# A change to a kernel

A Trainium2 kernel in Tile. Each change is traced through the code before it is run; then its result is given, and at the end why.

## The inputs

From the reference program:

~~~python
D_MODEL = 1024
BATCH = 1
SEQ = 1024
DEPTH = 2
GRID_W = 64
CTX_LEN = 256
BRANCH = 256
MIX_WIDTH = 4 * BRANCH
CONV_K = 3
ATT_HEADS = 4
ATT_KV_HEADS = 2
HEAD_DIM = 64
ROPE_THETA = 10000.0
Q_BLOCK = 128
HG_HEADS = 4
HG_DK = BRANCH // HG_HEADS
HG_DV = BRANCH // HG_HEADS
HG_CHUNK = 64
FN_GROUPS = 4
FN_DIM = BRANCH // FN_GROUPS
EPS = 1e-6
IN_SPLITS = (256, 256, 256, 256,
             256, 128, 128, 256,
             256, 256, 256, 256, 256,
             256, 256)
IN_COLS = 3584
DEPTH_2 = 1
N_ATTN_HEADS = 16
QK_NOPE_DIM = 64
QK_ROPE_DIM = 32
V_HEAD_DIM = 64
Q_LORA_RANK = 384
KV_LORA_RANK = 256
ATTN_SCALE = (QK_NOPE_DIM + QK_ROPE_DIM) ** -0.5
N_SSD_HEADS = 16
SSD_HEAD_DIM = 64
SSD_GROUPS = 2
HEADS_PER_GROUP = N_SSD_HEADS // SSD_GROUPS
SSD_STATE = 128
SSD_CONV = 5
SSD_CHUNK = 128
D_INNER = N_SSD_HEADS * SSD_HEAD_DIM
GN = SSD_GROUPS * SSD_STATE
XBC_WIDTH = D_INNER + 2 * GN
ATTN_WIDTH = N_ATTN_HEADS * V_HEAD_DIM
D_FF = 2816
FFN_CONV = 3
def setup_inputs(seed=0):
    out = dict(first_inputs(seed))
    for name, value in second_inputs(seed + 1).items():
        if name != "x":
            out[name + "_2"] = value
    return out
def setup_inputs(seed=0):
    import zlib
    import numpy as np
    out = dict(_drawn_inputs(seed))
    spreads = {}
    factors = {'ctx': 8.0,
     'c_ctx': 6.066,
     'q_norm_g': 8.0,
     'k_norm_g': 8.0,
     'hgrn_lb': 5.538,
     'hgrn_norm_g': 3.657,
     'ctx_2': 3.024,
     'q_norm_2': 8.0,
     'ssd_conv_b_2': 5.704,
     'ssd_d_2': 7.409,
     'ffn_conv_b_2': 8.0}
    for name, (base, spread) in spreads.items():
        noise = np.random.default_rng([zlib.crc32(name.encode()), seed]).standard_normal(out[name].shape)
        drawn = base * np.exp(spread * noise) if base else spread * noise
        out[name] = __import__('jax').numpy.asarray(drawn.astype(out[name].dtype))
    for name, factor in factors.items():
        out[name] = (out[name] * factor).astype(out[name].dtype)
    return out
~~~

## The kernel

This version passes the check below. Parts that the changes do not touch are left out, as marked.

~~~python
from contextlib import ExitStack
from itertools import chain, cycle
import numpy as np
import concourse.bacc as bacc
import concourse.bass as bass
import concourse.tile as tile
from concourse import mybir
from concourse.bass_utils import run_bass_kernel_spmd
F32 = mybir.dt.float32
F32R = mybir.dt.float32r
I32 = mybir.dt.int32
U32 = mybir.dt.uint32
# ... lines 13 to 15 left out
PSUM = bass.MemoryType.PSUM
DRAM = bass.MemoryType.DRAM
P = 128
T = 1024
TC = 256
TA = T + TC
D = 1024
EPS = 1e-6
LAT = ((0, 512), (512, 512))
CTX = ((T, TC),)
ALL = LAT + CTX
# ... lines 27 to 30 left out
IN_TILES = ("q0 q1 k0 v0 hq0 hq1 ff0 ff1 fb0 fb1 hi0 hi1 fu0 fu1 cc0 cv0 cz0 cb0 cc1 cv1 cz1 cb1 "
            "az0 az1 hz0 hz1 fz0 fz1").split()
IN2_COLS = dict(cq=0, ckv=384, z=672, xs=1696, B=2720, C=2976)
IN2_TILES = ("cq0 cq1 cq2 ckv0 ckv1 kd0 B0 B1 C0 C1 xs0 xs1 xs2 xs3 xs4 xs5 xs6 xs7 z0 z1 z2 z3 z4 z5 z6 z7").split()
# ... lines 35 to 41 left out
                    ("a_log", 1), ("dt_bias", 1)):
        VEC[name] = (at, n)
        at += n
    return at
NVEC = _vec_layout()
def f32(t):
    return t.bitcast(F32)
EB, EH, EL, LOG, TAIL, MX, LAG = 3, 3, 3, (), 2, 4, 1
NP = 2
MM = 0.213
# ... lines 52 to 57 stand in the diff
HO_ORDER = 0, 1, 2, 3, 6, 7, 4, 5
MO = 5, 36
MO_ORDER = [8, 0, 9, 1, 10, 2, 11, 3, 12, 4, 13, 5, 14, 6, 15, 7]
ENG_C = lambda k: (k.V,)
ENG_L = lambda k: (k.V,)
SW = 6.0, 0.4, 1.2, 1.5, 2.0
HG_WAIT = 14.0, 1.0, 3.0, 2.0, 2.0, 3.0
class Kern:
    def __init__(self, tc, ctx):
        self.tc = tc
        self.nc = nc = tc.nc
        self.V, self.G, self.S, self.PE = nc.vector, nc.gpsimd, nc.scalar, nc.tensor
        self.const = ctx.enter_context(tc.tile_pool(name="const", bufs=1))
        self.tp = ctx.enter_context(tc.tile_pool(name="tp", bufs=2))
        self.dram = ctx.enter_context(tc.tile_pool(name="dr", bufs=1, space=DRAM))
        self.ps = ctx.enter_context(tc.tile_pool(name="ps", bufs=2, space=PSUM))
# ... lines 74 to 77 left out
        self.lane, self.owed = iter(()), 0.0
# ... lines 79 to 81 left out
    def setup(self, io):
        V, G, S = self.V, self.G, self.S
# ... lines 84 to 95 left out
        for b in range(2):
            t = self.const.tile([P, 8, 4], F32R, name=f"act{b}")
            for s in range(2):
                a = act[:, 2 * b + s, :].rearrange("p (k o) -> p k o", o=1)
                S.activation(t[:, :, s:s + 1], a, AF.Copy)
                V.tensor_tensor(t[:, :, 2 + s:3 + s], a, f32(t)[:, :, s:s + 1], op=ALU.subtract)
            self.act.append(t)
# ... lines 103 to 109 left out
    def load(self, out, in_):
        self.nc.sync.dma_start(out=out, in_=in_)
    def store(self, out, in_):
        self.nc.sync.dma_start(out=out, in_=in_)
    def psum(self, tag="mm", shape=(P, 512), bufs=None):
        bufs = bufs or {"mm": 3, "t": 3, "o": 2}[tag]
        return self.ps.tile(list(shape), F32, tag=tag, name=tag, bufs=bufs)
    def tmp(self, tag, shape=(P, 512), dt=F32, bufs=2):
        bufs = {"sp": 3, "acc": 1}.get(tag, bufs)
        return self.tp.tile(list(shape), dt, tag=tag, name=tag, bufs=bufs)
    def ctmp(self, pool, tag, shape, bufs):
        return pool.tile(list(shape), F32, tag=tag, name=tag, bufs=bufs)
# ... lines 122 to 125 left out
    def held(self, pool, tag, n):
        return pool.tile([P, n], F32, tag=f"{tag}_{n}", name=tag, bufs=1 if n == TC else 2)
    def evac(self, out, in_, scale=None):
        self.flip ^= 1
        if self.flip:
            self.S.activation(out, in_, AF.Copy, scale=1.0 if scale is None else scale)
# ... lines 132 to 135 left out
    def fill(self, n):
        self.calls += 1
        return next(self.filler, 0.0) if n and self.calls % n == 0 else 0.0
    def dense(self, us):
        self.owed += us
        while self.owed > 0:
            step = next(self.lane, us)
# ... lines 143 to 146 left out
    def dense_to(self, out, names):
        while not all(x in out for x in names.split()):
            next(self.lane)
            self.owed = 0.0
    def weights(self, ap, n, width=P, subs=None, raws=None):
        out = []
        for a in range(0, n, WTILE):
            m = min(WTILE, n - a)
            raw = (raws or self.wp).tile([P, WTILE], F32, tag="wr", name="wr", bufs=14 if raws else 3)[:, :m]
            hi = self.wp.tile([P, WTILE], F32R, tag="wh", name="wh", bufs=6)[:, :m]
            lo = self.wp.tile([P, WTILE], F32R, tag="wl", name="wl", bufs=6)[:, :m]
            self.load(raw, ap[:, a:a + m])
            self.S.activation(hi, raw, AF.Copy)
            (next(subs) if subs else self.G).tensor_tensor(lo, raw, f32(hi), op=ALU.subtract)
            out += [(hi[:, k:k + width], lo[:, k:k + width]) for k in range(0, m, width)]
        return out
    def mm3(self, out, terms):
        n, i = 3 * len(terms), 0
        for (ah, al), (bh, bl) in terms:
            for a, b in ((ah, bh), (ah, bl), (al, bh)):
                self.PE.matmul(out, a, b, start=i == 0, stop=i == n - 1)
                i += 1
    def rsqrt(self, v, n, tag="rs"):
        V = self.V
        i = self.tmp(tag + "i", (P, 32), I32)
# ... lines 172 to 174 left out
        for it in range(3):
            t = self.tmp(tag + "t", (P, 32))
            V.tensor_tensor(t[:, :n], y, y, op=ALU.mult)
            V.scalar_tensor_tensor(t[:, :n], t[:, :n], -0.5, v, op0=ALU.mult, op1=ALU.mult)
            z = self.tmp(tag + "y", (P, 32))
# ... lines 180 to 182 left out
    def rstd(self, sq, n, count, heads=1):
        s = self.psum("t")
        self.rstd_sum(s, sq, n, heads)
# ... lines 186 to 194 left out
    def rstd_spread(self, r, n, heads):
        nt = n // P
# ... lines 197 to 206 left out
    def split(self, hi, lo, x):
        self.S.activation(hi, x, AF.Copy)
        self.V.tensor_tensor(lo, x, f32(hi), op=ALU.subtract)
    def modulation(self, w, act, bias, tiles, out, subs=None, raws=None):
        V, PE = self.V, self.PE
        subs = subs or cycle((V,))
        for j in tiles:
            row = self.psum()[0:4]
            for c in range(4):
                parts = self.weights(w[j // 4, c], 1024, 512, subs, raws)
# ... lines 217 to 233 left out
        self.V.scalar_tensor_tensor(out, scale, 1.0, gb, op0=ALU.add, op1=ALU.mult)
        return out
    def sumsq(self, tiles, n, engine=None):
# ... lines 237 to 256 left out
    def project(self, ws, x, k_tiles, blocks, uses, fill=2, order=None):
        wks = [self.weights(w, k_tiles * P) for w in ws]
        for t0, n in blocks:
# ... lines 260 to 262 left out
            for wk, use in zip(wks, uses):
                ps = self.psum()[:, :n]
# ... lines 265 to 274 left out
    def run_all(self, lane):
        for _ in lane:
            pass
    def silu2(self, out, x, t):
        self.S.activation(t, x, AF.Tanh, scale=0.5)
        self.V.scalar_tensor_tensor(out, t, 1.0, x, op0=ALU.add, op1=ALU.mult)
# ... lines 281 to 286 left out
    def hybrid_in(self, x, layer, w_in, need_ctx, names, out):
        names = names.split()
        while names:
            now = names[:2] if names[0] == "fu0" else names[:1]
            names = names[len(now):]
            blocks = ALL if need_ctx or now[0][:2] in ("k0", "v0", "ff", "fb", "hi") else LAT
# ... lines 293 to 299 left out
    def hybrid_conv_in(self, pool, x, layer, w_in, need_ctx, y):
        V, G, S = self.V, self.G, self.S
        blocks = ALL if need_ctx else LAT
# ... lines 303 to 326 left out
    def gqa_heads(self, pool, src, n, gain):
        V, S = self.V, self.S
# ... lines 329 to 332 left out
        for t0, m in ALL:
# ... lines 334 to 340 left out
        for t0, m in ALL:
# ... lines 342 to 346 left out
            if t0 < T:
                rope = self.ctmp(pool, "rope", (P, 2, 512), 1)
# ... lines 349 to 356 left out
        V = self.V
# ... lines 358 to 364 left out
        V.tensor_reduce(r, m, axis=AX.X, op=ALU.min)
# ... lines 366 to 369 left out
    def weigh(self, pool, out, keys, n, scores, v, beside, pieces):
        V, G, S, PE = self.V, self.G, self.S, self.PE
        o = self.psum("o")[:, :n]
        es, waiting, sent = [], [], []
# ... lines 374 to 378 left out
        done = 0
        for i, j in enumerate(keys):
# ... lines 381 to 390 left out
            waiting.append((v(j), hi, lo))
# ... lines 392 to 399 left out
        for _ in beside or ():
# ... lines 401 to 405 left out
    def weigh_end(self):
# ... lines 407 to 410 left out
        V, S, PE = self.V, self.S, self.PE
        n = o.shape[1]
        nq = n // P
# ... lines 414 to 427 left out
        V, G, S = self.V, self.G, self.S
# ... lines 429 to 439 left out
        V, S = self.V, self.S
# ... lines 441 to 455 left out
    def gqa_queries(self, pool, src, layer, n):
        V, S = self.V, self.S
        x = self.gqa_heads(pool, src, n, self.qg[:, layer:layer + 1])
        qs = []
# ... lines 460 to 466 left out
    def gqa(self, pool, layer, src, need_ctx, y):
        n = TA if need_ctx else T
        self.small = "t"
        kd = self.dram.tile([P, TA], F32, name=f"kr_{layer}")
        self.store(kd, self.gqa_heads(pool, src["k0"], TA, self.vec("k_norm_g", layer, 1)))
        vt = self.gqa_values(pool, src["v0"])
        ks, qs = {}, {}
# ... lines 474 to 484 left out
        def weigh(i, t0, m, h, b, beside, pieces):
            def scores(j):
                s = self.psum("t")[:, :m]
                cs = slice(j * P, (j + 1) * P)
# ... lines 489 to 491 left out
            keys = range(TA // P) if t0 < T else range(T // P, TA // P)
# ... lines 493 to 512 left out
        V, S = self.V, self.S
# ... lines 514 to 527 left out
        V.tensor_tensor(self.lb_diff, self.log_1mlb, self.log_lb, op=ALU.subtract)
    def hgrn_gates(self, pool, src, layer, d, c):
        V, S = self.V, self.S
# ... lines 531 to 534 left out
        S.activation(e, e, AF.Exp, scale=-1.0)
        S.activation(e, e, AF.Ln, bias=1.0)
        V.scalar_tensor_tensor(lf, x, 0.0, e, op0=ALU.min, op1=ALU.subtract)
        V.tensor_tensor(k, lf, x, op=ALU.subtract)
# ... lines 539 to 541 left out
        S.activation(e, lf, AF.Abs, bias=self.lb_diff[:, d, c:c + 1])
        S.activation(k, k, AF.Exp, bias=self.log_1mlb[:, d, c:c + 1])
        S.activation(e, e, AF.Exp, scale=-1.0)
        S.activation(e, e, AF.Ln, bias=1.0)
        V.tensor_scalar(lf, lf, self.log_1mlb[:, d, c:c + 1], self.log_lb[:, d, c:c + 1], op0=ALU.add, op1=ALU.max)
        V.tensor_tensor(lf, lf, e, op=ALU.add)
        return lf, k
    def hgrn(self, pool, layer, src, need_ctx, y):
        V, G, S, PE = self.V, self.G, self.S, self.PE
# ... lines 551 to 565 left out
        for c in range(2):
# ... lines 567 to 575 left out
            keys, cums, ends = [], [], []
            for d, nm in ((0, "ff"), (1, "fb")):
# ... lines 578 to 596 left out
                for (t0, n), kt in zip(ALL, kts):
                    self.dense(HG_WAIT[1])
                    t = self.psum("t")
                    for j in range(n // P):
                        cs, ks = slice(j * P, (j + 1) * P), slice(t0 + j * P, t0 + (j + 1) * P)
# ... lines 602 to 620 left out
    def hgrn_block(self, pool, layer, c, t0, n, src, vt, state, mask, cum, key, y):
        V, G, S, PE = self.V, self.G, self.S, self.PE
# ... lines 623 to 631 left out
        def operands(lv):
# ... lines 633 to 642 left out
            qv, kv = halves(qh, b), halves(kh, b)
# ... lines 644 to 655 left out
        for lv in range(len(HG_LEVELS) + 1):
# ... lines 657 to 660 left out
            for h in range(2):
                r = slice(64 * h, 64 * h + 64)
                s = self.psum("t")
                for j in range(m):
                    cs = slice(j * P, (j + 1) * P)
# ... lines 666 to 672 left out
        qd = []
# ... lines 674 to 680 left out
        for j in range(m):
            cs = slice(j * P, (j + 1) * P)
# ... lines 683 to 689 left out
        sq = temp()
        S.activation(sq, os_, AF.Square, scale=0.5)
# ... lines 692 to 699 left out
    def fourier(self, pool, src, t0, n, chan, alt, pos, y):
        V, G, S, PE = self.V, self.G, self.S, self.PE
# ... lines 702 to 716 left out
        nt = nh // P
# ... lines 718 to 733 left out
        for c in range(2):
            cs = slice(c * P, (c + 1) * P)
# ... lines 736 to 764 left out
    def hybrid_out(self, pool, layer, y, src, w_out, h_old, gate, t0, n, beside):
        V, G, S = self.V, self.G, self.S
        s = int(t0 >= T)
        hs, ls = {}, {}
# ... lines 769 to 806 left out
    def hybrid_mix(self, layer, io, x, need_ctx, inputs, close_x):
        def pool_of(name, side="left"):
            return self.tc.tile_pool(name=f"{name}{layer}", bufs=1, side=side, reuse_waits="tile")
        w = io["w_in"][layer]
        y = [self.dram.tile([P, TA], F32, name=f"y{layer}_{k}") for k in range(8)]
        src = {}
# ... lines 813 to 845 left out
    def first_block(self, io):
        tc, V = self.tc, self.V
        def pool_x(name):
            ctx = ExitStack()
            return ctx.enter_context(tc.tile_pool(name=name, bufs=1, side="right", reuse_waits="tile")), ctx
# ... lines 851 to 855 left out
        def inputs():
            with tc.tile_pool(name="start", bufs=6, side="left", reuse_waits="tile") as sp:
                first = self.modulation(io["w_mod"][0], self.act[0], self.vec("b_mod", 0, 24), (8, 12, 0, 4), mod[0],
                                        cycle((V, self.G, V)), sp)
                def load(t0, n):
                    s = int(t0 >= T)
                    out = []
                    for k in range(8):
                        out.append(sp.tile([P, n], F32, name=f"h{t0}_{k}", bufs=1))
                        self.load(out[-1], h[s][k * P:(k + 1) * P, t0 - s * T:t0 - s * T + n])
                    return out
                next(first)
                next(first)
                next(first)
                tiles = load(*LAT[0])
                sums = self.sumsq(tiles, 512)
                self.run_all(first)
                gain = self.gain(mod[0][:, 8:16], self.vec("norm_g", 0, 8), "gain0")
                for t0, n in ALL:
                    s = int(t0 >= T)
                    if t0:
                        tiles = load(t0, n)
                        sums = self.sumsq(tiles, n)
                        yield 5.0
                    yield from self.normed(xp, tiles, sums, t0, n, [gain[:, k, s:s + 1] for k in range(8)],
                                           [mod[0][:, k, s:s + 1] for k in range(8)], x)
        self.filler = chain(
# ... lines 883 to 885 left out
        y, src = self.hybrid_mix(0, io, x, True, inputs(), xctx.close)
# ... lines 887 to 890 left out
        def inputs1(y, src, xp, x):
            with tc.tile_pool(name="out0", bufs=1, side="left", reuse_waits="tile") as pool:
                more = iter(())
                for t0, n in ALL:
                    s = int(t0 >= T)
                    ts, sums = self.hybrid_out(pool, 0, y, src, io["w_out"][0], h, mod[0][:, 16:24], t0, n, more)
                    if s == 0:
                        for m, t in enumerate(ts):
                            self.store(h1[0][m * P:(m + 1) * P, t0:t0 + n], t)
                    more = self.normed(xp, ts, sums, t0, n, [gain1[:, k, s:s + 1] for k in range(8)],
                                       [mod[1][:, k, s:s + 1] for k in range(8)], x)
                yield 5.0
                yield from more
        y, src = self.hybrid_mix(1, io, x, False, inputs1(y, src, xp, x), xctx.close)
        self.rp = self.rows.enter_context(tc.tile_pool(name="rows", bufs=1, side="right", reuse_waits="tile"))
# ... lines 906 to 910 left out
        def normed2(pool, ts, sums, t0, n):
# ... lines 912 to 914 left out
            yield 3.0
            r = self.rstd_spread(r, n, 1)
            sums = self.tmp("sp")[:, :n]
            for k, t in enumerate(ts):
                V.scalar_tensor_tensor(t, t, self.vec("final_g", k, 1), r, op0=ALU.mult, op1=ALU.mult)
                self.store(x1[k * P:(k + 1) * P, t0:t0 + n], t)
                self.add_square(sums, t, k == 0)
            yield 14.0
            yield from self.normed(xp, ts, sums, t0, n, [gain[:, k, 0:1] for k in range(8)],
                                   [mod2[:, k, 0:1] for k in range(8)], x)
        def inputs2(y, src):
            with tc.tile_pool(name="out1", bufs=1, side="left", reuse_waits="tile") as pool:
                def context():
                    ts, sums = [], self.tmp("sp")[:, :TC]
                    for k in range(8):
                        if k % 2 == 0:
                            t = pool.tile([P, 512], F32, tag="h", name="h", bufs=10)
                        ts.append(t[:, k % 2 * TC:k % 2 * TC + TC])
                        self.load(ts[-1], io["ctx2T"][k * P:(k + 1) * P])
                        self.add_square(sums, ts[-1], k == 0)
                    yield
                    yield from self.normed(cp, ts, sums, T, TC, [gain[:, k, 1:2] for k in range(8)],
                                           [mod2[:, k, 1:2] for k in range(8)], x)
                more = context()
                for t0, n in LAT:
                    ts, sums = self.hybrid_out(pool, 1, y, src, io["w_out"][1], h1, mod[1][:, 16:24], t0, n, more)
                    more = normed2(pool, ts, sums, t0, n)
                yield 5.0
                yield from more
        return x, x1, mod2, inputs2(y, src), xctx, cctx
    def second_in(self, x, w_in, names, blocks, out, done, engines):
        V, G, S = self.V, self.G, self.S
        engines = cycle(engines)
        for name in names.split():
# ... lines 949 to 951 left out
            if name not in out:
                out[name] = self.dram.tile([P, TA], F32, name=f"s2_{name}")
            if kind not in ("xs", "B", "C"):
                yield from self.project([w], x, 8, blocks, [self.spill(out[name])], 1)
                done[name] = True
                continue
            n_all = sum(n for _, n in blocks)
            first = blocks[0][0]
# ... lines 960 to 962 left out
            yield from self.project([w], x, 8, blocks,
                                    [lambda t0, n, ps: self.evac(u[:, 2 + t0 - first:2 + t0 - first + n], ps)], 1)
            j = {"xs": 0, "B": 8, "C": 10}[kind] + i
            cw, b = self.ssd_half[:, 5 * j:5 * j + 5], self.ssd_half[:, 60 + j:61 + j]
            for t0, n in blocks:
                s0 = t0 - first
                c = self.tmp("sp")
                t = c[:, n:] if n == TC else self.tmp("sp")
                c = c[:, :n]
                E = next(engines)
# ... lines 973 to 978 left out
                self.store(out[name][:, t0:t0 + n], t)
            done[name] = True
    def normed_store(self, temp, src, blocks, gain, out):
        for t0, n in blocks:
            ts = []
            for x in src:
                t = temp()[:, :n]
                self.load(t, x[:, t0:t0 + n])
                ts.append(t)
            self.dense(4.0)
            s = self.psum("t")
            self.rstd_sum(s, self.sumsq(ts, n), n, 1)
            r = self.rstd_root(s, n // P, len(src) * P)
            self.dense(4.0)
            r = self.rstd_spread(r, n, 1)
# ... lines 994 to 1090 stand in the diff
            G.memset(f32(qt[h])[zero], 0.0)
            G.memset(f32(kt[h])[zero], 0.0)
            G.memset(f32(kt[h])[MLA_TOP[h], 0], 1.0)
        def operands(p, h):
            self.dense_to(done, f"q{p} q{8 + p // 2} k{p}")
            if p == 0:
                G.dma_start(out=kt[h][MLA_ROT[h]], in_=krd)
            G.dma_start(out=qt[h][32 * h:32 * h + 96], in_=qd[2 * p + h])
# ... lines 1099 to 1105 stand in the diff
            def scores(a, c):
                c0, w = ALL[c]
                s = self.psum()[:, :w]
                PE.matmul(s, qt[h][:, 0, t0 + a * P:t0 + (a + 1) * P], kt[h][:, 0, c0:c0 + w])
                return s
            return self.put_max(qt[h][MLA_TOP[h], 1, t0:t0 + m], m // P, [w for _, w in ALL], scores)
        def weigh(p, h, t0, m, beside):
            def scores(j):
                s = self.psum("t")[:, :m]
                kh, kl = (kt[h][:, a, j * P:(j + 1) * P] for a in range(2))
                qh, ql = (qt[h][:, a, t0:t0 + m] for a in range(2))
                PE.matmul(s, kh, qh, start=True, stop=False)
                PE.matmul(s, kh, ql, start=False, stop=False)
                PE.matmul(s, kl, qh, start=False, stop=True)
                return s
            a, v = (2 * p + h) % 4, vt[p // 2]
            self.weigh(pool, y[p][64 * h:64 * h + 64, t0:t0 + m], range(nk), m, scores, lambda j: v[:, j, a], beside, 12)
        operands(0, 0)
        vt, last = {0: values(0)}, None
        operands(0, 1)
# ... lines 1126 to 1132 stand in the diff
                    now = maxima(p, h, t0, m)
                    if last:
                        weigh(*last, now)
                    else:
                        for _ in now:
                            self.dense(ML[0])
                        self.dense(ML[1])
                    last = p, h, t0, m
                    if t0 == 0 and p + h:
                        nxt = 2 * p + h + 1
                        if nxt < 16:
                            operands(nxt // 2, nxt % 2)
                        if nxt % 4 == 2 and nxt // 4 < 3:
                            vt[nxt // 4 + 1] = values(nxt // 4 + 1)
        weigh(*last, None)
    def ssd_steps(self, pool, src):
        V, G, S, PE = self.V, self.G, self.S, self.PE
        nc_ = TA // P
        r, f, b = slice(64, 128), slice(64, 96), slice(96, 128)
        zt = pool.tile([P, nc_, 2, 2, 16], F32, name="zt")
        et = pool.tile([P, nc_, 2, 16], F32, name="et")
        cs = pool.tile([P, T], F32R, name="cs")
# ... lines 1155 to 1162 left out
        for t0, n in CTX + LAT:
            m, c0 = n // P, t0 // P
            x, e, dt, cum, w = (temp()[:, :n] for _ in range(5))
            def chunked(t):
                return t[r].rearrange("p (c s) -> p c s", s=P)
            self.load(x[r], src["kd0"][r, t0:t0 + n])
# ... lines 1169 to 1176 left out
            if t0 < T:
                hi = temp(F32R)
                S.activation(hi[r, :n], cum[r], AF.Copy)
                S.activation(cs[0:64, t0:t0 + n], cum[r], AF.Copy)
                V.tensor_tensor(cs[r, t0:t0 + n], cum[r], f32(hi)[r, :n], op=ALU.subtract)
            ends = self.tmp("ends", (P, 4))[:, :m]
            for q, last in ((f, P - 1), (b, 0)):
                V.tensor_copy(ends[q], cum[q].rearrange("p (c s) -> p c s", s=P)[:, :, last])
            V.tensor_tensor(chunked(w), ends[r].rearrange("p (c o) -> p c o", o=1).to_broadcast([64, m, P]), chunked(cum),
                            op=ALU.subtract)
# ... lines 1187 to 1190 left out
            V.tensor_tensor(e[r], e[r], cum[r], op=ALU.subtract)
# ... lines 1192 to 1205 left out
        return zt, et, cs, temp
    def ssd(self, pool, src, done, steps, g, sums, y):
        V, G, S, PE = self.V, self.G, self.S, self.PE
        nc_, nl = TA // P, T // P
        zt, et, cs, temp = steps
        hs = slice(8 * g, 8 * g + 8)
# ... lines 1212 to 1220 left out
        for t0, n in CTX + LAT[::-1]:
# ... lines 1222 to 1224 left out
            if t0 < T:
                t = self.psum("t")
                for j in range(m):
                    c = slice(j * P, (j + 1) * P)
# ... lines 1229 to 1234 left out
            xf = [temp() for _ in range(4)]
            for k in range(4):
                self.load(xf[k][:, :n], src[f"xs{4 * g + k}"][:, t0:t0 + n])
            for j in range(m):
# ... lines 1239 to 1244 left out
                self.store(xtok[c0 + j], u)
        enter, state = {}, {}
        def step(d, c, first):
# ... lines 1248 to 1250 left out
            V.tensor_tensor(heads(xt), heads(xt), per_head(zt[:, c, 1, d, hs]), op=ALU.mult)
# ... lines 1252 to 1256 left out
            else:
                V.tensor_tensor(heads(s), heads(state[d]), per_head(et[:, c, d, hs]), op=ALU.mult)
# ... lines 1259 to 1266 left out
        for half, (t0, n) in enumerate(LAT):
# ... lines 1268 to 1273 left out
            for p in range(4 * g, 4 * g + 4):
                def weights(head):
                    ed = []
                    for d in range(2):
                        row = 32 * d + head
                        s = self.psum("t")
                        PE.matmul(s, self.sel[:, row:row + 1].to_broadcast([P, P]), cs[:, t0:t0 + n],
                                  start=True, stop=False)
                        PE.matmul(s.rearrange("p (c s) -> p c s", s=P), self.identr,
                                  self.neg[:, d:d + 1].to_broadcast([P, 4, P]), start=False, stop=True)
                        e = temp()
                        for j in range(4):
                            S.activation(e[:, j * P:(j + 1) * P], s[:, j * P:(j + 1) * P], AF.Exp,
                                         bias=zt[:, c0 + j, 0, d, head:head + 1])
                        ed.append(e)
                    V.tensor_tensor(ed[0], ed[0], ed[1], op=ALU.add)
                    V.tensor_tensor(ed[0], ed[0], cb[:, c0:c0 + 4].rearrange("p c s -> p (c s)"), op=ALU.mult)
                    return ed[0]
                def values(h, e):
                    k = (2 * p + h - 8 * g) * 64
                    for j in range(4):
                        PE.matmul(od[64 * h:64 * h + 64, j * P:(j + 1) * P], xt[j][:, k:k + 64], e[:, j * P:(j + 1) * P])
# ... lines 1296 to 1342 left out
        V, G, S = self.V, self.G, self.S
# ... lines 1344 to 1368 left out
        V, G, S = self.V, self.G, self.S
# ... lines 1370 to 1382 left out
    def mixer_out(self, y, early, close, r_ssd, w_out, blocks, beside):
        with ExitStack() as ctx:
            xp = ctx.enter_context(self.tc.tile_pool(name="mo_x", bufs=1, side="left", reuse_waits="tile"))
            for (t0, n, _, raw, acc), more in zip(blocks, beside):
                cuts = (0, n) if n <= 512 else (0, n // 2, n)
                x = early + self.mixer_parts(xp, y, r_ssd, t0, n, MO_ORDER[len(early):])
                for m in range(8):
                    wk = self.weights(w_out[m, 0], 1024) + self.weights(w_out[m, 1], 1024)
                    for c0, c1 in zip(cuts, cuts[1:]):
                        ps = self.psum()[:, :c1 - c0]
# ... lines 1393 to 1402 left out
    def add_square(self, acc, x, first):
        q = acc if first else self.tmp("sq")[:, :x.shape[1]]
# ... lines 1405 to 1407 left out
    def mixer_end(self, x_old, block, gain):
        t0, n, x_new, raw, acc = block
        V, G = self.V, self.G
        pieces = [(a, min(a + 384, n)) for a in range(0, n, 384)]
        def roots(sums):
            out = []
            for a, b in pieces:
                s = self.psum("t")
                self.rstd_sum(s, sums[:, a:b], b - a, 1)
                out.append(self.rstd_root(s, (b - a) // P, D))
            return out
        rs = roots(acc)
        yield
        for (a, b), r in zip(pieces, rs):
            r = self.rstd_spread(r, b - a, 1)
            for m in range(8):
                t, o = self.tmp("nt")[:, :b - a], self.tmp("sp")[:, :b - a]
# ... lines 1425 to 1428 left out
                self.store(x_new[m * P:(m + 1) * P, a:b], t)
                self.add_square(acc[:, a:b], t, m == 0)
            yield
        yield
        rs = roots(acc)
        yield
        for (a, b), r in zip(pieces, rs):
            V.tensor_copy(acc[:, a:b], self.rstd_spread(r, b - a, 1))
    def ffn_in(self, pool, half, blocks, pre_gain, shift):
        V, S = self.V, self.S
        t0 = 510 * half
        xs = []
        for k in range(8):
# ... lines 1442 to 1444 left out
            for p0, p1, x, r in self.of_blocks(blocks, t0, t0 + 514):
# ... lines 1446 to 1449 left out
            V.scalar_tensor_tensor(b, t, shift[k], f32(a), op0=ALU.add, op1=ALU.subtract)
            xs.append((a, b))
        return xs
    def of_blocks(self, blocks, t0, t1):
        for b0, n, x, _, r in blocks:
            a, b = max(t0, b0), min(t1, b0 + n)
            if a < b:
                yield a, b, x[:, a - b0:b - b0], r[:, a - b0:b - b0]
    def feed_forward(self, xp, xs, blocks, w_up, w_down, pre_gain, shift, post_gain, out, more):
        V, G, S, PE = self.V, self.G, self.S, self.PE
        with ExitStack() as ctx:
            hp = ctx.enter_context(self.tc.tile_pool(name="ff_h", bufs=1, side="left", reuse_waits="tile"))
            for half in range(2):
                hs = []
                for m in range(22):
                    wg = self.weights(w_up[m, 0], 1024)
                    wv = self.weights(w_up[m, 1], 1024)
                    def up(ps, w, c0, c1):
                        self.mm3(ps[:, :c1 - c0], [(w[k], (xs[k][0][:, c0:c1], xs[k][1][:, c0:c1])) for k in range(8)])
# ... lines 1469 to 1471 left out
                    up(v, wv, 2 * half, 2 * half + 512)
                    gs = xp.tile([P, 516], F32, tag="gs", name="gs", bufs=2)
                    G.memset(gs[:, 515 * half:515 * half + 1], 0.0)
                    S.activation(gs[:, 1:259], g1[:, :258], AF.Copy)
                    S.activation(gs[:, 259:515], g2[:, :256], AF.Copy)
                    o = 2 * half
                    w, b = self.vec("ffn_conv_w", 3 * m, 3), self.vec("ffn_conv_b", m, 1)
                    c = self.ctmp(xp, "fc", (P, 514), 3)[:, :512]
# ... lines 1480 to 1486 left out
                    self.split(hi, lo, c)
                    hs.append((hi, lo))
                    next(more, None)
                if half == 0:
                    xs = self.ffn_in(xp, 1, blocks, pre_gain, shift)
                else:
                    res = [f32(xp.tile([P, 514], F32R, tag="fx", name="res", bufs=16))[:, :512] for _ in range(8)]
                fs = []
                acc = self.tmp("acc")
                for m in range(8):
                    ps = self.psum()
                    self.mm3(ps, list(zip(self.weights(w_down[m], 22 * P), hs)))
                    f = hp.tile([P, 512], F32, tag="ff", name="ff", bufs=8)
                    self.evac(f, ps)
                    self.add_square(acc, f, m == 0)
                    fs.append(f)
                r = self.rstd(acc, 512, D)
                for m, f in enumerate(fs):
                    o = res[m] if half else self.tmp(("nt", "sp")[m % 2])
                    for p0, p1, x, _ in self.of_blocks(blocks, 512 * half, 512 * half + 512):
# ... lines 1507 to 1509 left out
                    self.store(out[m * P:(m + 1) * P, 512 * half:512 * half + 512], o)
    def weight_pool(self, bufs):
        ctx = ExitStack()
        self.wp = ctx.enter_context(self.tc.tile_pool(name="wp", bufs=bufs, side="left", reuse_waits="tile"))
        return ctx
    def second_block(self, io, x, x1, mod, inputs, xctx, cctx, out):
        tc, V, G, S = self.tc, self.V, self.G, self.S
        src = {}
# ... lines 1518 to 1520 left out
        with tc.tile_pool(name="conv2c", bufs=1, side="right", reuse_waits="tile") as self.cpool:
            self.lane = self.second_in(x, w_in, "kd0 ckv0 ckv1 B0 B1 xs0 xs1 xs2 xs3 xs4 xs5 xs6 xs7", CTX, src, {},
                                       ENG_C(self))
            for us in inputs:
                self.dense(us)
            self.run_all(self.lane)
        cctx.close()
        with tc.tile_pool(name="ssd", bufs=1, side="left", reuse_waits="tile") as pool:
            done = {}
            qd = [self.dram.tile([96, 2, T], F32, name=f"qd{h}") for h in range(16)]
# ... lines 1531 to 1547 stand in the diff
        mo = ExitStack()
        def before_last():
            for t0, n in LAT:
                V.tensor_copy(r_ssd[:, t0:t0 + n], self.rstd(r_ssd[:, t0:t0 + n], n, D))
            rx = self.rows.enter_context(tc.tile_pool(name="rx", bufs=1, side="right", reuse_waits="tile"))
            for t0, n in ((0, 640), (640, 384)):
                blocks.append((t0, n, self.dram.tile([D, n], F32, name=f"x2_{t0}"),
                               self.dram.tile([D, n], F32, name=f"raw_{t0}"), rx.tile([P, n], F32, name=f"r_x{t0}")))
# ... lines 1556 to 1562 stand in the diff
            V.tensor_tensor(t, mod[:, 8 * chunk:8 * chunk + 8, 0], g, op=ALU.mult)
            return t
        g2, g5 = gated(2, self.vec("mix_post"), "g2"), gated(5, self.vec("ffn_post"), "g5")
        pre = self.gain(mod[:, 32:40], self.vec("ffn_pre"), "gainf")[:, :, 0]
        shift = [mod[:, 24 + k, 0:1] for k in range(8)]
        xs = []
        with ExitStack() as ctx:
            def first():
                yield from self.mixer_end(x1, blocks[0], g2)
                self.xp = ctx.enter_context(tc.tile_pool(name="ff_x", bufs=1, side="right", reuse_waits="tile"))
                xs.extend(self.ffn_in(self.xp, 0, blocks, pre, shift))
            self.mixer_out(y, early, mo.close, r_ssd, io["w_out_2"], blocks, (iter(()), first()))
            self.feed_forward(self.xp, xs, blocks, io["w_up"], io["w_down"], pre, shift, g5, out,
                              self.mixer_end(x1, blocks[1], g2))
    def run(self, io, out):
        self.io = io
        self.setup(io)
        with ExitStack() as self.rows, self.weight_pool(3):
# ... lines 1581 to 1590 left out
def _constants():
# ... lines 1592 to 1617 left out
    for g in range(2):
        s = slice(64 * g, 64 * g + 64)
# ... lines 1620 to 1625 left out
        return np.concatenate([np.cos(a), np.sin(a)], axis=1).astype(f32_).reshape(-1, P, n)
# ... lines 1627 to 1632 left out
    c["rope2"] = np.stack([np.tile(np.cos(ang), (4, 1)), np.tile(np.sin(ang) * sign, (4, 1))], axis=1).astype(f32_)
# ... lines 1634 to 1637 left out
def _pack_second(a):
# ... lines 1639 to 1642 left out
    kr, f, b = w[:, 640:672], w[:, 3232:3248], w[:, 3248:3264]
    kd = np.concatenate([kr, kr, f, f, b, b], axis=1)
    tiles = []
    for n in IN2_TILES:
        kind = n.rstrip("0123456789")
        i = int(n[len(kind):])
        tiles.append(_tiles(kd if kind == "kd" else w[:, IN2_COLS[kind] + i * P:IN2_COLS[kind] + (i + 1) * P])[0])
    o["w_in_2"] = np.stack(tiles)
    q = a["w_q_up_2"][0].reshape(384, 16, 96)
    o["w_q_up"] = np.concatenate([_tiles(np.ascontiguousarray(q[:, :, :64]).reshape(384, 1024)),
                                  _tiles(np.ascontiguousarray(q[:, :, 64:]).reshape(384, 512))])
    kv = a["w_kv_up_2"][0].reshape(256, 16, 128)
    o["w_k_up"] = _tiles(np.ascontiguousarray(kv[:, :, :64]).reshape(256, 1024))
    o["w_v_up"] = _tiles(np.ascontiguousarray(kv[:, :, 64:]).reshape(256, 1024), width=256)
# ... lines 1657 to 1662 left out
def _pack_first(a):
    o = {}
    o["xT"] = np.ascontiguousarray(a["x"][0].T)
    o["ctxT"] = np.ascontiguousarray(a["ctx"][0].T)
# ... lines 1667 to 1671 left out
def _vecs(a):
# ... lines 1673 to 1680 left out
    rows = lambda d: np.concatenate([pairs(d), pairs(d)])
    v.update({
# ... lines 1683 to 1689 left out
        "ffn_conv_b": _cols(a["ffn_conv_b_2"]), "a_log": rows(a["ssd_a_log_2"][0]), "dt_bias": rows(a["ssd_dt_bias_2"][0]),
# ... lines 1691 to 1701 left out
    io = {n: nc.dram_tensor(n, x.shape, mybir.dt.from_np(x.dtype), kind="ExternalInput").ap()
          for n, x in arrays.items()}
# ... lines 1704 to 1708 left out
~~~

## The check

Each version is built for the chip and then run in the instruction-level simulator with its race detector on. The run must end, and the outputs must be finite and agree with the reference within bounds. A version can fail by a data race, a semaphore race, a deadlock, NaN or inf, wrong values, a read of memory that it has not written, or a refusal by the build. The simulator fills memory that was never written with NaN and refuses most reads of bytes that still belong to an earlier tile. Tile gives a tile its slot at its first write; tiles of one tag take their slots in the order in which the code first writes them, while other ready work may be reordered; a deadlock over slots is found when the kernel is built.

## Change 1, to the kernel above

~~~diff
--- before.py
+++ after.py
@@ -52,6 +52,7 @@
 GD, GX, HW, FO_WAIT = 0.4, 2, 5, 1.5
 TINY = 1e-37
 ML = 1.0, 5.0
+QP = 2
 MLA_ROT, MLA_TOP = (slice(64, 96), slice(32, 64)), (slice(96, 97), slice(0, 1))
 NA = 1, 4, 6
 HO = 1, 3, 5, 7
@@ -994,97 +995,103 @@
             for k, t in enumerate(ts):
                 self.V.scalar_tensor_tensor(t, t, gain[:, k:k + 1], r, op0=ALU.mult, op1=ALU.mult)
                 self.store(out[k][:, t0:t0 + n], t)
-    def parts(self, pool, src, blocks):
+    def parts(self, pool, name, src, blocks):
         out = {}
         for t0, n in blocks:
             hs, ls = [], []
             for k, x in enumerate(src):
                 t = self.ctmp(pool, "np", (P, 512), 3)[:, :n]
                 self.load(t, x[:, t0:t0 + n])
-                hs.append(pool.tile([P, n], F32R, name=f"np{t0}_{k}"))
-                ls.append(pool.tile([P, n], F32R, name=f"nq{t0}_{k}"))
+                hs.append(pool.tile([P, n], F32R, name=f"{name}h{t0}_{k}"))
+                ls.append(pool.tile([P, n], F32R, name=f"{name}l{t0}_{k}"))
                 self.split(hs[-1], ls[-1], t)
             out[t0] = hs, ls
         return out
     def split_scaled(self, out, x, scale=1.0):
         self.S.activation(out[:, 0], x, AF.Copy, scale=scale)
         self.V.scalar_tensor_tensor(out[:, 1], x, scale, f32(out)[:, 0], op0=ALU.mult, op1=ALU.subtract)
-    def mla_queries(self, pool, src, w_q, qd, done):
-        V = self.V
-        rope2 = pool.tile([P, 2, T], F32, name="rope2")
-        self.load(rope2, self.io["rope2"])
-        x = self.parts(pool, src, LAT)
-        for m in (0, 8, 1, 9, 2, 3, 4, 10, 5, 6, 11, 7):
+    def mla_operands(self, pool, src, io, kv, done):
+        V, S = self.V, self.S
+        qd, kd, krd, vd = kv
+        w_q, w_k, w_v = io["w_q_up"], io["w_k_up"], io["w_v_up"]
+        def two():
+            return pool.tile([P, 2, 512], F32R, tag="qp", name="qp", bufs=QP)
+        def rotate(t, n, t0, rows=slice(0, P)):
+            rope = pool.tile([P, 2, 512], F32, tag="rope2", name="rope2")
+            self.load(rope[rows], self.io["rope2"][rows, :, t0:t0 + 512])
+            s = self.tmp("nt")[rows, :n]
+            V.stream_shuffle(s, t, [j ^ 8 for j in range(32)])
+            V.tensor_tensor(s, s, rope[rows, 1], op=ALU.mult)
+            V.tensor_tensor(t, t, rope[rows, 0], op=ALU.mult)
+            V.tensor_tensor(t, t, s, op=ALU.add)
+        xq = self.parts(pool, "cq", src["cq"], LAT)
+        for t0, n in ALL:
+            kr = self.tmp("sq")[0:32, :n]
+            self.load(kr, src["kd0"][0:32, t0:t0 + n])
+            if t0 < T:
+                rotate(kr, n, t0, slice(0, 32))
+            q = two()[0:32, :, :n]
+            self.split(q[:, 0], q[:, 1], kr)
+            self.store(krd[:, :, t0:t0 + n], f32(q))
+        x = self.parts(pool, "ckv", src["ckv"], ALL)
+        def queries(m):
             wk = self.weights(w_q[m], 384)
             for t0, n in LAT:
                 ps = self.psum()
-                self.mm3(ps, [(wk[k], (x[t0][0][k], x[t0][1][k])) for k in range(3)])
+                self.mm3(ps, [(wk[k], (xq[t0][0][k], xq[t0][1][k])) for k in range(3)])
                 yield 9 * MM
-                q = pool.tile([P, 2, 512], F32R, tag="qp", name="qp", bufs=2)
+                q = two()
                 if m < 8:
                     self.split_scaled(q, ps, float(96 ** -0.5))
                     for h in range(2):
                         self.store(qd[2 * m + h][32 * h:32 * h + 64, :, t0:t0 + n], f32(q)[64 * h:64 * h + 64])
                     continue
-                t = self.ctmp(pool, "qt", (P, 512), 2)
+                t = self.tmp("sq")
                 self.evac(t, ps, float(96 ** -0.5))
-                s = self.ctmp(pool, "qs", (P, 512), 2)
-                V.stream_shuffle(s, t, [j ^ 8 for j in range(32)])
-                V.tensor_tensor(s, s, rope2[:, 1, t0:t0 + n], op=ALU.mult)
-                V.tensor_tensor(t, t, rope2[:, 0, t0:t0 + n], op=ALU.mult)
-                V.tensor_tensor(t, t, s, op=ALU.add)
+                rotate(t, n, t0)
                 self.split(q[:, 0], q[:, 1], t)
                 for i in range(4):
                     r = 64 if i % 2 == 0 else 0
                     self.store(qd[4 * (m - 8) + i][r:r + 32, :, t0:t0 + n], f32(q)[32 * i:32 * i + 32])
             done[f"q{m}"] = True
-    def mla_keys(self, pool, src, w_k, w_v, kd, krd, vd, done):
-        V, S = self.V, self.S
-        for t0, n in ALL:
-            kr, tab, s = (self.tmp(x) for x in ("nt", "sq", "sp"))
-            kr = kr[0:32, :n]
-            self.load(kr, src["kd0"][0:32, t0:t0 + n])
-            if t0 < T:
-                tb2 = self.tmp("sp")
-                self.load(tab[0:32], self.io["rope2"][0:32, 0, t0:t0 + n])
-                self.load(tb2[0:32], self.io["rope2"][0:32, 1, t0:t0 + n])
-                V.stream_shuffle(s[0:32], kr, [j ^ 8 for j in range(32)])
-                V.tensor_tensor(s[0:32], s[0:32], tb2[0:32], op=ALU.mult)
-                V.tensor_tensor(kr, kr, tab[0:32], op=ALU.mult)
-                V.tensor_tensor(kr, kr, s[0:32], op=ALU.add)
-            q = pool.tile([32, 2, 512], F32R, tag="krp", name="krp")[:, :, :n]
-            self.split(q[:, 0], q[:, 1], kr)
-            self.store(krd[:, :, t0:t0 + n], f32(q))
-        x = self.parts(pool, src["ckv"], ALL)
-        for p in range(8):
-            if p % 2 == 0:
-                g = p // 2
-                wv = self.weights(w_v[g], 512, 256)
-                for j in range(TA // P):
-                    t0, n = next(b for b in ALL if b[0] <= j * P < b[0] + b[1])
-                    cs = slice(j * P - t0, j * P - t0 + P)
-                    ps = self.psum()[:, :256]
-                    self.mm3(ps, [((x[t0][0][k][:, cs], x[t0][1][k][:, cs]), wv[k]) for k in range(2)])
-                    yield 3 * MM
-                    v = pool.tile([P, 4, P], F32R, tag="vp", name="vp", bufs=2)
-                    pv = ps.rearrange("p (h d) -> p h d", d=64)
-                    S.activation(v[:, :, 0:64], pv, AF.Copy)
-                    V.tensor_tensor(v[:, :, 64:P], pv, f32(v)[:, :, 0:64], op=ALU.subtract)
-                    self.store(vd[g][:, j], f32(v).rearrange("p h d -> p (h d)"))
-                done[f"v{g}"] = True
+        def keys(p):
             wk = self.weights(w_k[p], 256)
             for t0, n in ALL:
                 ps = self.psum()[:, :n]
                 self.mm3(ps, [(wk[k], (x[t0][0][k], x[t0][1][k])) for k in range(2)])
                 yield 6 * MM * n / 512
-                q = pool.tile([P, 2, 512], F32R, tag="kp", name="kp", bufs=2)[:, :, :n]
+                q = two()[:, :, :n]
                 self.split(q[:, 0], q[:, 1], ps)
                 self.store(kd[p][:, :, t0:t0 + n], f32(q))
             done[f"k{p}"] = True
-    def mla(self, pool, kv, done, before_last, y):
+        def values(g):
+            wv = self.weights(w_v[g], 512, 256)
+            for j in range(0, TA // P, 2):
+                q = two()
+                for i in range(2):
+                    t0, n = next(b for b in ALL if b[0] <= (j + i) * P < b[0] + b[1])
+                    cs = slice((j + i) * P - t0, (j + i) * P - t0 + P)
+                    ps = self.psum()[:, :256]
+                    self.mm3(ps, [((x[t0][0][k][:, cs], x[t0][1][k][:, cs]), wv[k]) for k in range(2)])
+                    yield 3 * MM
+                    v = q[:, i].rearrange("p (h d) -> p h d", d=P)
+                    pv = ps.rearrange("p (h d) -> p h d", d=64)
+                    S.activation(v[:, :, 0:64], pv, AF.Copy)
+                    V.tensor_tensor(v[:, :, 64:P], pv, f32(v)[:, :, 0:64], op=ALU.subtract)
+                self.store(vd[g][:, j:j + 2], f32(q))
+            done[f"v{g}"] = True
+        yield from chain(queries(0), queries(8), keys(0), values(0))
+        for p in range(1, 8):
+            yield from queries(p)
+            yield from keys(p)
+            if p % 2:
+                if p < 7:
+                    yield from queries(8 + (p + 1) // 2)
+                    yield from values((p + 1) // 2)
+    def mla(self, pool, more, kv, done, before_last, y):
         G, PE = self.G, self.PE
         qd, kd, krd, vd = kv
-        nk = TA // P
+        nk, pools = TA // P, [pool]
         qt = [pool.tile([P, 2, T], F32R, name=f"q{h}") for h in range(2)]
         kt = [pool.tile([P, 2, TA], F32R, name=f"k{h}") for h in range(2)]
         for h, zero in enumerate((slice(96, 128), slice(0, 32))):
@@ -1099,7 +1106,10 @@
             G.dma_start(out=kt[h][64 * h:64 * h + 64], in_=kd[p][64 * h:64 * h + 64])
         def values(g):
             self.dense_to(done, f"v{g}")
-            v = pool.tile([P, nk, 4, P], F32R, tag="v", name="v", bufs=2)
+            if g == 1:
+                self.run_all(self.lane)
+                pools.append(more())
+            v = pools[g % 2].tile([P, nk, 4, P], F32R, tag="v", name="v")
             G.dma_start(out=v.rearrange("p j h d -> p j (h d)"), in_=vd[g])
             return v
         def maxima(p, h, t0, m):
@@ -1126,7 +1136,6 @@
         self.small = "mm"
         for p in range(8):
             if p == 7:
-                self.run_all(self.lane)
                 before_last()
             for h in range(2):
                 for t0, m in LAT:
@@ -1531,17 +1540,13 @@
             kd = [self.dram.tile([P, 2, TA], F32, name=f"kd{p}") for p in range(8)]
             krd = self.dram.tile([32, 2, TA], F32, name="krd")
             vd = [self.dram.tile([P, TA // P, 512], F32, name=f"vd{g}") for g in range(4)]
-            def right(name):
-                return tc.tile_pool(name=name, bufs=1, side="right", reuse_waits="tile")
             def lane():
                 with tc.tile_pool(name="conv2", bufs=1, side="left", reuse_waits="tile") as self.cpool:
                     yield from self.second_in(x, w_in, "kd0 B0 C0 xs0 xs1 xs2 xs3 z0 z1 z2 z3 cq0 cq1 cq2 ckv0 ckv1 "
                                               "B1 C1 xs4 xs5 xs6 xs7 z4 z5 z6 z7", LAT, src, done, ENG_L(self))
                 xctx.close()
-                with right("mq") as q:
-                    yield from self.mla_queries(q, src["cq"], io["w_q_up"], qd, done)
-                with right("mkv") as q:
-                    yield from self.mla_keys(q, src, io["w_k_up"], io["w_v_up"], kd, krd, vd, done)
+                with tc.tile_pool(name="mq", bufs=1, side="right", reuse_waits="tile") as q:
+                    yield from self.mla_operands(q, src, io, (qd, kd, krd, vd), done)
             self.lane = lane()
             self.ssd_all(pool, io, src, done, r_ssd, y)
         blocks, early = [], []
@@ -1556,7 +1561,9 @@
             self.early = mo.enter_context(tc.tile_pool(name="mo_p", bufs=1, side="right", reuse_waits="tile"))
             early.extend(self.mixer_parts(self.early, y, r_ssd, 0, 640, MO_ORDER[:3]))
         with tc.tile_pool(name="mla", bufs=1, side="left", reuse_waits="tile") as pool:
-            self.mla(pool, (qd, kd, krd, vd), done, before_last, y)
+            with ExitStack() as ctx:
+                self.mla(pool, lambda: ctx.enter_context(tc.tile_pool(name="mla2", bufs=1, side="left", reuse_waits="tile")),
+                         (qd, kd, krd, vd), done, before_last, y)
         self.weigh_end()
         def gated(chunk, g, name):
             t = self.const.tile([P, 8], F32, name=name)
~~~

### Trace

1. The hunks, in order.
- `QP = 2` is added.
- `parts` gains `name`, used in the tile names; the `np` tag is unchanged.
- `mla_queries` and `mla_keys` become `mla_operands`. It has one `qp` tag ([P,2,512], two slots) in place of `qp`, `kp`, `vp` and `krp`, a `rope2` tag of [P,2,512] with one slot, tmp tags `sq` and `nt` in place of `qt` and `qs`, and a new order of work.
- `mla` takes `more`. `values(1)` runs the lane out and opens a second pool, and the tag `v` gets one slot in each pool.
- `run_all` at `p == 7` goes.
- The two right-hand pools `mq` and `mkv` become one `mq`.
- An `ExitStack` holds `mla2`.

2. Names in the merged pool. Both `parts` calls now share a pool. The old names `np0_0` and `nq0_0` would have collided; `f"{name}h{t0}_{k}"` with "cq" and "ckv" gives `cqh0_0` and `ckvh0_0`, each its own one-slot tile. That is what the rename is for.

3. Does `rotate` read bytes that nobody wrote? For the key part, `rows` is 0:32. The load fills `rope[rows]` from `io["rope2"][rows, :, t0:t0 + 512]`, [32,2,512] from a table built as [128,2,1024]. The reads are `rope[rows, 1]` and `rope[rows, 0]`, the same 32 rows. The shuffle writes `s` before the multiply reads it. `kr` is loaded just before. For CTX (n=256) `if t0 < T` skips the rotation. For the queries `rows` is all 128 and `t` is filled by `evac`. All SBUF input pairs start at partition 0, so the quadrant condition on VectorE is met. The arithmetic is the removed code's.

4. One `rope2` slot: can it lock? Uses are two for the keys, then two per `queries(8..11)`. Each trip loads, reads twice on VectorE, and never yields inside. The next load waits only on earlier VectorE reads, which need nothing later.

5. The `qp` slots. In `queries` and `keys` the tile is made after the yield, split and stored before the next one. In `values`, `q = two()` stands before two yields, but its other users are in the same generator and run one after another. Trip j=0 fills `q[:, 0]` and `q[:, 1]`, then stores `vd[0][:, 0:2]`; middle j=4 takes block (512,512) with columns 0 and 128; last j=8 takes block (1024,256) at 0 and 128. The view `q[:, i]` of 512 becomes [P,4,128]; high goes to 0:64, low to 64:128, covering it all. The store is [P,2,512] on both sides. `vd[g]` is [P,10,512], so j+2 ends at 10.

6. The key-rotation store: `two()[0:32, :, :n]` gives [32,2,n], both halves written by `split`, matching `krd[:, :, t0:t0+n]`. Later readers of `krd` come after `dense_to(done, "q0 q8 k0")`, and this loop precedes all three.

7. Does every name in `done` appear before it is awaited, and is each generated once? The order is q0, q8, k0, v0; p=1: q1, k1, q9, v1; p=2: q2, k2; p=3: q3, k3, q10, v2; p=4: q4, k4; p=5: q5, k5, q11, v3; then p=6 and p=7. That is 12 queries, 8 keys and 4 values. `operands(0, 0)` gets q0, q8, k0; `values(0)` gets v0. At (p,h,t0)=(0,1,0), nxt=2: `operands(1, 0)` awaits q1, q8, k1, all reachable, and then `values(1)` awaits v1. `run_all` finishes the rest there, so the removed `run_all` at p=7 had nothing left to do. Afterwards `dense` uses `next(self.lane, us)`, which tolerates an exhausted lane.

8. Is a `v` slot taken over while still wanted? `vt[0]` serves p=0 and 1. The last call naming it, `weigh(1, 1, 512, ...)`, is issued at (2,0,0). `values(2)` comes at (2,1,0), nxt=6, two `weigh` calls later. `vt[1]` serves p=2 and 3, last named at (4,0,0); `values(3)` comes at (4,1,0). So the DMA into the single slot waits only on matmuls already in the code, and closes no cycle. `pools[g % 2]` sends 0 and 2 to `mla`, 1 and 3 to `mla2`; `pools.append(more())` runs before `pools[1]` is indexed.

9. Pool nesting. `run_all` ends the generator and so closes `mq` before `mla2` opens. `rx` and `mo_p` open on the right at p=7, after that. On the left `mla2` sits on `mla` and leaves first, by the inner `ExitStack`. If `mla2` covers bytes of the closed `mq`, `reuse_waits="tile"` governs it, and the `mq` work it waits for precedes it in the code.

10. Space.
- The new `mq`: cq parts 2×3×2×2048 = 24576, `np` 6144, ckv parts 2×2×(2048+2048+1024) = 20480, `qp` 8192, `rope2` 4096, together 63488 bytes per partition.
- The old `mq`: 8192+24576+6144+8192+4096+4096 = 55296. The growth is 8192.
- Beside `mla` the left side loses one `v`, 10×4×128×4 = 20480, so that stage shrinks.
- During the SSD stage `xctx.close()` runs just before `mq` opens. The full totals there depend on left-out lines. If `xp` holds eight high and low latent tiles of 1024 columns it frees 65536, which would cover 63488.

11. Temporary tags: the queries now take `sq` and `nt` from `tp`, two slots each. `t` and `s` are finished inside one stretch without a yield. In the printed code `add_square` and `mixer_end` do not hold these tags across `dense`. `put_max` and `weigh` are mostly left out.

12. A moved read: `parts(pool, "ckv", src["ckv"], ALL)` formerly ran after all twelve query projections; now it runs after the cq parts and the key rotation, before any of them. Is `src["ckv"]` stored by then? `normed_store` calls `dense`, which advances this very lane, so code order matters. Its callers are left out. The lane delivers `ckv1` ahead of ten more projections (`B1` to `z7`). Each has 8×3 matmuls per block over two blocks, about 48×0.213 = 10.2 of lane time, or about 100 in all. The `dense` calls in `normed_store` ask 8 per block, about 40 for the two cq blocks and three ckv blocks. If both run soon after `ckv1` is done, the stores precede the read; the printed lines cannot prove it.

13. Weighing. No printed line yields a fault: names, shapes, `done` order, slots and nesting all close. The riskiest new access is the earlier read of `src["ckv"]`; the lane's ten projections between `ckv1` and `xctx.close()` are what make it safe, with the caller unseen. Next is the 8192-byte growth of `mq` during the SSD stage. The forecast is that the version passes.

Verdict before the run: it passes the check (chance of passing: 77 in 100).

### Result

The version passed the check.

## Why change 1 passed

A near version deadlocked:

~~~text
DeadlockException: Deadlock detected!
Tile sp_31617 (needed by I-31619, InstDMACopy from kernel.py::112) is waiting for a slot of tag 'sp' (without tag= or offset=, a tile's tag is its name) of pool 'tp' (bufs=3); all of that tag's slots are held by sp_31589, sp_31597, sp_31607.
Tile np_22123 (needed by I-22124, InstDMACopy from kernel.py::112) is waiting for a slot of tag 'np' (without tag= or offset=, a tile's tag is its name) of pool 'mq' (bufs=3); all of that tag's slots are held by np_22105, np_22111, np_22117.
[cut]
~~~

From that version to this one:

~~~diff
--- before.py
+++ after.py
@@ -996,5 +996,5 @@
                 self.V.scalar_tensor_tensor(t, t, gain[:, k:k + 1], r, op0=ALU.mult, op1=ALU.mult)
                 self.store(out[k][:, t0:t0 + n], t)
-    def parts(self, pool, src, blocks):
+    def parts(self, pool, name, src, blocks):
         out = {}
         for t0, n in blocks:
@@ -1003,6 +1003,6 @@
                 t = self.ctmp(pool, "np", (P, 512), 3)[:, :n]
                 self.load(t, x[:, t0:t0 + n])
-                hs.append(pool.tile([P, n], F32R, name=f"np{t0}_{k}"))
-                ls.append(pool.tile([P, n], F32R, name=f"nq{t0}_{k}"))
+                hs.append(pool.tile([P, n], F32R, name=f"{name}h{t0}_{k}"))
+                ls.append(pool.tile([P, n], F32R, name=f"{name}l{t0}_{k}"))
                 self.split(hs[-1], ls[-1], t)
             out[t0] = hs, ls
@@ -1025,5 +1025,5 @@
             V.tensor_tensor(t, t, rope[rows, 0], op=ALU.mult)
             V.tensor_tensor(t, t, s, op=ALU.add)
-        xq = self.parts(pool, src["cq"], LAT)
+        xq = self.parts(pool, "cq", src["cq"], LAT)
         for t0, n in ALL:
             kr = self.tmp("sq")[0:32, :n]
@@ -1034,5 +1034,5 @@
             self.split(q[:, 0], q[:, 1], kr)
             self.store(krd[:, :, t0:t0 + n], f32(q))
-        x = self.parts(pool, src["ckv"], ALL)
+        x = self.parts(pool, "ckv", src["ckv"], ALL)
         def queries(m):
             wk = self.weights(w_q[m], 384)
~~~

The easiest break is the merged pool. `mla_operands` calls `parts` twice in one `mq`, opened with `bufs=1`. The message states the deciding rule: "without tag= or offset=, a tile's tag is its name".

In the near version both calls named tiles `np{t0}_{k}` and `nq{t0}_{k}`, so eight names were shared: k 0 and 1, t0 0 and 512, high and low. The ckv `np0_0` then needs the slot of the cq `np0_0`. That tile stays live until `queries(7)`, the last query projection, which the code places after `keys(0)`, and `keys(0)` reads the ckv parts. Both write tiles of the tag `mm`, whose first writes keep the order of the code, so the cycle is closed in the code.

The second message line fits. Three raw `np` tiles are held, likely those of the first three ckv pieces, each waiting for a `split` whose output has no slot, and `np_22123` is the fourth. The `sp` line is likely a consequence; the list is cut.

`name=f"{name}h{t0}_{k}"` and `name=f"{name}l{t0}_{k}"`, called with "cq" and "ckv", give every part its own slot. The kernel before the change repeated the names safely because `mq` and `mkv` were separate pools, one closed before the other opened. The failing build gave no program.

On a chip. No chip run of this version is shown, and a pass in the simulator leaves that open.

The trace in hindsight. The forecast was right. Step 2 decided it: it saw that `np0_0` and `nq0_0` would collide in the shared pool and quoted the new names that separate them, though it did not say that the collision would deadlock. Steps 10 and 12 rested on left-out lines: the SSD-stage space total, and the caller of `normed_store`. Step 11 was partial for the same reason. The pass settles that the space fits and, in the simulator, that `src["ckv"]` was written before the moved read. Step 13 ranked that read as riskiest; the near run shows that the tile names were a real risk in the same call.

To carry over. When two Tile pools are merged and a helper that names tiles is called twice in the result, list the default tags from both calls; a repeated name whose tag has one slot deadlocks if the first tile's last reader is held behind work that needs the second tile, for instance by the order of first writes in a tag that both write.
